# A change to a kernel

A Trainium2 kernel in raw Bass. Each change is traced through the code before it is run; then its result is given, and at the end why.

## The inputs

From the reference program:

~~~python
D_MODEL = 1024
BATCH = 1
SEQ = 128
DEPTH = 1
DEC_BATCH = 1
DEC_SEQ = 128
PAST_LEN = 128
GRID_W = 64
D_S5 = 768
S5_H = 16
N_S5_GROUPS = D_S5 // S5_H
S5_STATE = 64
D_FNET = D_MODEL - D_S5
N_FNET_GROUPS = 4
FNET_GW = D_FNET // N_FNET_GROUPS
N_EXPERTS = 32
TOP_K = 4
D_FF = D_MODEL
SWIGLU_LIMIT = 7.0
SWIGLU_ALPHA = 1.702
RMS_EPS = 1e-6
DT_MIN = 1e-3
DT_MAX = 1e-1
POS_TEMP = 10000.0
kernel_name = 'hymba_s5_fnet_moe_diffusion_step'
_drawn_inputs = setup_inputs
def setup_inputs(seed: int = 0) -> dict:
    key = jax.random.key(seed)
    ks = jax.random.split(key, 32)
    f32 = jnp.float32
    def nrm(k, shape, scale):
        return scale * jax.random.normal(k, shape, f32)
    G, P, H, E, D = N_S5_GROUPS, S5_STATE, S5_H, N_EXPERTS, D_MODEL
    lam_im = jnp.broadcast_to(jnp.pi * jnp.arange(P, dtype=f32), (DEPTH, 2, G, P)) + nrm(ks[7], (DEPTH, 2, G, P), 0.01)
    return {
        'x_prompt': nrm(ks[0], (BATCH, SEQ, D), 1.0),
        'x_sample': nrm(ks[1], (DEC_BATCH, DEC_SEQ, D), 1.0),
        'c': nrm(ks[2], (DEC_BATCH, D), 1.0),
        'state_s5_re': nrm(ks[3], (DEC_BATCH, DEPTH, 2, G, P), 0.3),
        'state_s5_im': nrm(ks[4], (DEC_BATCH, DEPTH, 2, G, P), 0.3),
        'c_ctx': nrm(ks[5], (D,), 1.0),
        'w_ada': nrm(ks[6], (DEPTH, D, 6 * D), D ** -0.5),
        'b_ada': nrm(ks[8], (DEPTH, 6 * D), 0.01),
        'norm1_g': 1.0 + nrm(ks[9], (DEPTH, D), 0.02),
        'w_in': nrm(ks[10], (DEPTH, D, D), D ** -0.5),
        's5_lam_re': -0.5 + nrm(ks[11], (DEPTH, 2, G, P), 0.01),
        's5_lam_im': lam_im,
        's5_log_dt': jax.random.uniform(ks[12], (DEPTH, 2, G), f32, math.log(DT_MIN), math.log(DT_MAX)),
        's5_b_re': nrm(ks[13], (DEPTH, 2, G, P, H), (2 * H) ** -0.5),
        's5_b_im': nrm(ks[14], (DEPTH, 2, G, P, H), (2 * H) ** -0.5),
        's5_c_re': nrm(ks[15], (DEPTH, 2, G, H, P), (2 * P) ** -0.5),
        's5_c_im': nrm(ks[16], (DEPTH, 2, G, H, P), (2 * P) ** -0.5),
        's5_d': nrm(ks[17], (DEPTH, D_S5), 1.0),
        's5_w_glu': nrm(ks[18], (DEPTH, D_S5, D_S5), D_S5 ** -0.5),
        'w_fnet': nrm(ks[19], (DEPTH, N_FNET_GROUPS, FNET_GW, FNET_GW), FNET_GW ** -0.5),
        'w_out': nrm(ks[20], (DEPTH, D, D), D ** -0.5),
        'norm2_g': 1.0 + nrm(ks[21], (DEPTH, D), 0.02),
        'w_router': nrm(ks[22], (DEPTH, D, E), D ** -0.5),
        'b_router': nrm(ks[23], (DEPTH, E), 0.01),
        'w_gate': nrm(ks[24], (DEPTH, E, D, D_FF), D ** -0.5),
        'b_gate': nrm(ks[25], (DEPTH, E, D_FF), 0.01),
        'w_up': nrm(ks[26], (DEPTH, E, D, D_FF), D ** -0.5),
        'b_up': nrm(ks[27], (DEPTH, E, D_FF), 0.01),
        'w_down': nrm(ks[28], (DEPTH, E, D_FF, D), D_FF ** -0.5),
        'b_down': nrm(ks[29], (DEPTH, E, D), 0.01),
        'norm_f_g': 1.0 + nrm(ks[30], (D,), 0.02),
    }
def setup_inputs(seed=0):
    import zlib
    import numpy as np
    out = dict(_drawn_inputs(seed))
    spreads = {}
    factors = {'s5_lam_re': 3.835,
     'b_router': 3.139,
     'b_gate': 8.0,
     'b_up': 8.0,
     'b_down': 8.0,
     'norm_f_g': 2.764}
    for name, (base, spread) in spreads.items():
        noise = np.random.default_rng([zlib.crc32(name.encode()), seed]).standard_normal(out[name].shape)
        drawn = base * np.exp(spread * noise) if base else spread * noise
        out[name] = __import__('jax').numpy.asarray(drawn.astype(out[name].dtype))
    for name, factor in factors.items():
        out[name] = (out[name] * factor).astype(out[name].dtype)
    return out
~~~

## The kernel

This version passes the check below. Parts that the changes do not touch are left out, as marked.

~~~python
import math
from contextlib import ExitStack
import numpy as np
import concourse.bass as bass
from concourse import mybir
F32 = mybir.dt.float32
BF16 = mybir.dt.bfloat16
I32 = mybir.dt.int32
ALU = mybir.AluOpType
ACT = mybir.ActivationFunctionType
AX = mybir.AxisListType
P = 128
D = 1024
L = 128
KD = D // P
CH = 4
NC = L // CH
G = 48
NP = G // 2
HS = 16
ST = 64
DS5 = G * HS
NCT = DS5 // P
TC = 2 * NC
NE = 32
SL_ = 64
NR = NE + 4 * 2 * L // SL_
NRT = NR + 1
HALF = 512
MODW = 256
SPLIT = 8
EPS = 1e-6
TWO_PI = 2.0 * math.pi
C1 = 6.28125
C2 = float(np.float32(np.round((TWO_PI - C1) * 2.0 ** 20) / 2.0 ** 20))
C3 = TWO_PI - C1 - C2
ROUND_MAGIC = 1.5 * 2.0 ** 23
NSLOT = 8
K_ROWS = KD
def pair_slot(e, m):
    return (3 * e + m) % (NSLOT // 2)
_C = {}
# ... lines 43 to 47 left out
CW = _w
def constant_tile():
    t = np.zeros((P, CW), np.float32)
    def put(name, a):
        t[:a.shape[0], _C[name][0]:_C[name][0] + a.shape[1]] = a
# ... lines 53 to 62 left out
    tt = CH * (r % NC) + r // NC
# ... lines 64 to 70 left out
    put("iota", np.tile(np.arange(256.0), (P, 1)))
    put("eye", np.tile(np.eye(NE), (4, 1)))
    return t
def position_table():
    t = np.arange(L)
    q = D // 4
    omega = (np.float32(1.0) / np.float32(10000.0) ** (np.arange(q, dtype=np.float32) / np.float32(q))).astype(np.float32)
    def emb(p):
        a = p.astype(np.float32)[:, None] * omega[None]
        return np.concatenate([np.sin(a), np.cos(a)], -1)
    return np.concatenate([emb(t // 64), emb(t % 64)], -1).astype(np.float32)
def build(nc, cst_d, pos_d, x_prompt, x_sample, c_lat, st_re, st_im, c_ctx, w_ada, b_ada, norm1_g, w_in,
# ... lines 83 to 86 left out
    with ctx:
        BASE = 16512
        SLOT = 4 * D * 4
        RING = BASE
        E_OFF = RING + 3 * SLOT
        W_OFF = RING + 6 * SLOT
        R_OFF = W_OFF + 8 * D * 4
        top = [0]
        def at(name, off, shape, dt=F32):
            n = int(np.prod(shape[1:])) * (2 if dt == BF16 else 4)
            top[0] = max(top[0], off + n)
            return nc.alloc_sbuf_tensor_at(name, shape, dt, offset=off)
# ... lines 99 to 102 left out
        U = at("U", E_OFF + 30720, [P, G, TC])
        DU = at("DU", E_OFF + 30720 + 12288, [P, NP, TC])
# ... lines 105 to 110 left out
        SL = at("SL", W_OFF, [P, 2, 2, NC + 1, G])
# ... lines 112 to 114 left out
        GT = at("GT", R_OFF, [P, G, P])
# ... lines 116 to 119 left out
        h2 = at("h2", R_OFF, [P, 2, D])
        bdn = at("bdn", R_OFF + 8192, [NE, D])
        braw = at("braw", R_OFF + 12288, [96, 2, D])
        MISC = R_OFF + 20480
        T_OFF = R_OFF + 24576
        T = at("T", T_OFF, [P, NP, CH * HS])
        bias3 = at("bias3", T_OFF, [96, 2, D], BF16)
        wrt = at("wrt", T_OFF + 4096, [P, KD, NE])
        G_OFF = T_OFF + 6144
        tmpg = at("tmpg", G_OFF, [P, CH, HS, NP])
        KK = at("KK", G_OFF, [P, 6, 7 * HS])
        tmpc = at("tmpc", G_OFF + 6144, [P, 5, HS, NP])
        SM = G_OFF + 6144 + 7680
        wglu = at("wglu", G_OFF, [P, NCT, DS5])
        X_OFF = G_OFF + 18432
        x_tok = at("x_tok", X_OFF, [P, 2, D])
        mod = at("mod", X_OFF + 8192, [P, 6 * MODW])
        HT_OFF = X_OFF + 8192 + 6144
        hT = at("hT", HT_OFF, [P, KD, 256])
        ycT = at("ycT", HT_OFF, [P, KD, 256])
        CO = HT_OFF + 8192
        cst = at("cst", CO, [P, CW])
# ... lines 142 to 153 left out
        sqj = at("sqj", R_OFF + 12288, [P, D])
        otmp = at("otmp", R_OFF + 10240, [P, HALF])
        g2s = at("g2s", HT_OFF, [P, D])
        gfs = at("gfs", HT_OFF + 4096, [P, D])
        assert top[0] <= 229344, top[0]
        def C(name, rows=slice(None)):
            a, b = _C[name]
            return cst[rows, a:b]
        PT = at("PT", SM, [P, 288])
        natL = at("natL", T_OFF, [96, P])
        natS = at("natS", T_OFF + 512, [96, P])
        natT = at("natT", T_OFF + 1024, [G, 2, ST])
        natD = at("natD", T_OFF + 1536, [NP, 2, CH, HS])
        natCc = at("natCc", T_OFF + 2048, [16, P])
        rawT = at("rawT", T_OFF + 2560, [G, 2])
        rawD = at("rawD", T_OFF + 2592, [NP, 2, HS])
        Ap = at("Ap", SM + 1152, [P, 2, 5, G])
        Fp = at("Fp", SM + 1152 + 1920, [P, 2, CH, G])
        sc = at("sc", T_OFF + 2752, [P, 16, G])
        cT = at("cT", T_OFF + 2752 + 3072, [P, 16])
        Xs = at("Xs", G_OFF, [P, HALF])
        XT = at("XT", G_OFF + 2048, [P, 4, P])
        gcl = at("gcl", G_OFF + 4096, [P, HALF])
        sgm = at("sgm", G_OFF + 6144, [P, HALF])
        upc = at("upc", G_OFF + 8192, [P, HALF])
        acts = at("acts", G_OFF + 10240, [P, HALF])
        actT = at("actT", G_OFF + 12288, [P, 4, P])
        ys = at("ys", G_OFF + 14336, [P, HALF])
        sel = at("sel", G_OFF + 16384, [P, 2, SL_])
        selw = at("selw", G_OFF + 16384 + 512, [P, 2, 2, SL_])
        selb = at("selb", G_OFF + 16384 + 1536, [96, SL_], BF16)
        selT = at("selT", T_OFF + 5120, [P, 2 * P])
        lg = at("lg", MISC, [P, 2, NE])
        m8 = at("m8", MISC + 256, [P, 2, 8])
        gt = at("gt", MISC + 320, [P, 2, NE])
        eq = [at(f"eq{i}", MISC + 576 + 256 * i, [P, 2, NE]) for i in range(2)]
        ex = at("ex", MISC + 1088, [P, 2, NE])
        rank = at("rank", MISC + 1344, [P, 2, NE])
        comb = at("comb", MISC + 1600, [P, 2, NE])
        r1c = at("r1c", MISC + 1856, [P, 8])
        cnt = at("cnt", MISC + 1888, [NE, 8])
        cmp = at("cmp", MISC + 1920, [NE, 52])
        brt_f = at("brt_f", MISC + 2944, [1, 64])
        tbl = at("tbl", MISC + 2144, [1, 160], I32)
        brt = at("brt", MISC + 2784, [1, NE])
        combT = at("combT", T_OFF + 5120, [NE, 256])
        r1 = at("r1", G_OFF + 4096, [96, 2, D])
        ps = ctx.enter_context(nc.psum_tensor("ps", [P, 8, HALF], F32))
        kd_dram = nc.dram_tensor("k_windows", [G * HS, 7 * HS], F32, kind="Internal").ap()
        S = {}
        def sem(name):
            if name not in S:
                S[name] = ctx.enter_context(nc.semaphore(name))
            return S[name]
        NB = 5
        STAGES = (("params", 1), ("B", 4), ("Cc", 4), ("gt0", 6), ("gt1", 6), ("m12", 1),
# ... lines 210 to 219 left out
        def bank(stage, i=0):
            return ps[:, (first[stage] + i) % NB, :]
        def claim(pe, stage, i=0):
            n = first[stage] + i
            if n >= NB:
                pe.wait_ge(bank_drained[n % NB], n // NB)
            return ps[:, n % NB, :]
        def filled(eng, stage, i=0):
            eng.wait_ge(bank_full, first[stage] + i + 1)
            return ps[:, (first[stage] + i) % NB, :]
        def drained(ins, stage, i=0):
            ins.then_inc(bank_drained[(first[stage] + i) % NB], 1)
        OUT = [[ps[:, 2 * tau + dh, :] for dh in range(2)] for tau in range(2)]
        pG, pU, pX, pT = (ps[:, b, :] for b in (4, 5, 6, 7))
        early = [("ada", 0, 0), ("ada", 0, 1), ("ada", 1, 0), ("ada", 1, 1), ("w_in", 0, 0), ("w_in", 0, 1)]
        early += [("ada", j, b) for j in range(2, 6) for b in range(2)]
        early_id = {u: n + 1 for n, u in enumerate(early)}
        early_in = [sem(f"early_in{i}") for i in range(3)]
        early_used = [sem(f"early_used{i}") for i in range(3)]
        def early_wait(eng, unit):
            n = early_id[unit]
            eng.wait_ge(early_in[n % 3], 16 * (n // 3 + (1 if n % 3 else 2)))
            return ring[n % 3]
        def early_release(ins, unit):
            ins.then_inc(early_used[early_id[unit] % 3], 1)
        def mod_bank(j):
            col = (j % 2) * MODW
            return ps[:, 5 if j == 5 else 5 + j // 2, col:col + MODW]
        block = ctx.enter_context(nc.Block())
        def tok_rows(j, s):
            b = (j % 2) * 64 + s * 32
            return slice(b, b + 32), j // 2
        def store_tokens(eng, j):
            for s, t in ((0, y_prompt), (1, y_sample)):
                rows, tau = tok_rows(j, s)
                eng.dma_start(t[0].rearrange("(c j) d -> j c d", j=CH)[j], h2[rows, tau, :]).then_inc(sem("y_out"), 16)
        W6 = [(w_gate, 0), (w_gate, 1), (w_up, 0), (w_up, 1), (w_down, 0), (w_down, 1)]
        UNITS = ("g0", "g1", "u0", "u1", "d0", "d1")
        unit_in = [sem(f"expert_{u}_in") for u in UNITS]
        unit_used = [sem(f"expert_{u}_used") for u in UNITS]
        def halves(w, e, b):
            return w[0, e].rearrange("(b k p) c -> b p k c", b=2, p=P)[b]
        @block.sync
        def _(sp):
            def load(dst, src, s):
                sp.dma_start(dst, src).then_inc(sem(s), 16)
# ... lines 266 to 310 left out
            def first_expert(i):
                if i < 3:
                    last = max(n for n in early_id.values() if n % 3 == i)
                    sp.wait_ge(early_used[i], last // 3 + 1)
                sp.dma_start(ring[i][:, :, :], halves(W6[i][0], 0, W6[i][1])).then_inc(unit_in[i], 16)
# ... lines 316 to 338 left out
            def refill(e, phase, i, done, done_before):
                sp.wait_ge(unit_in[i], 16 * e)
                if i >= 2:
                    sp.wait_ge(unit_used[i - 2], done)
                else:
                    sp.wait_ge(unit_used[i + 4], done_before)
                w = W6[i][0][0].rearrange("e (b k p) c -> e b p k c", b=2, p=P)
                sp.dma_start(ring[2 * pair_slot(phase, i // 2) + i % 2][:, :, :],
                             w[bass.ds(e, 1), W6[i][1]].rearrange("e p k c -> (e p) k c")).then_inc(unit_in[i], 16)
            def first_round(e):
                return sp.value_load(tbl[0:1, bass.ds(e + 2 * NRT, 1)], min_val=1, max_val=NR)
# ... lines 350 to 367 left out
        def scan(eng, chain, parts):
            count = [0]
            last = [0] * len(parts)
            def put(i, ins):
                count[0] += 1
                ins.then_inc(chain, 1)
                last[i] = count[0]
            def settle(i):
                if last[i]:
                    eng.wait_ge(chain, last[i])
# ... lines 378 to 402 left out
            for i in range(len(parts)):
                settle(i)
        def loc_out(copy, b, kb, r):
            for d in range(2):
                o = SL[:, r, d, 1 - d:1 - d + NC, 8 * kb:8 * kb + 8].rearrange("p c x -> p x c")
                ins = copy(o, b[:, d * 256:(d + 1) * 256].rearrange("p (x c) -> p x c", c=NC))
            return ins
        def twice(b):
            return b.rearrange("p (g h) -> p g h", h=HS).unsqueeze(2).broadcast_to([64, 24, 2, HS])
        def zc_view(i):
            return zc[:, :, P * i:P * (i + 1)].rearrange("p j (g h) -> p g j h", h=HS)
        @block.gpsimd
        def _(pool):
            n = [0]
            def link(ins):
                n[0] += 1
                ins.then_inc(sem("pool_chain"), 1)
                pool.wait_ge(sem("pool_chain"), n[0])
# ... lines 421 to 424 left out
            pool.wait_ge(sem("small_in"), 16 * 8)
            pool.tensor_copy(natT[:, :, :], rawT[:, :].unsqueeze(2).broadcast_to([G, 2, ST])).then_inc(sem("nat_rep"), 1)
            pool.tensor_copy(natD[:, :, :, :], rawD[:, :, :].unsqueeze(2).broadcast_to([NP, 2, CH, HS]))\
                .then_inc(sem("nat_rep"), 1)
# ... lines 429 to 478 left out
            pool.sem_inc(sem("bias_rest"), 1)
            pool.tensor_copy(bias3[32:64, :, :], r1[32:64, :, :]).then_inc(sem("bias_second"), 1)
            pool.wait_ge(sem("bias_third"), 1)
            link(pool.tensor_tensor(r1[64:96, :, :], r1[64:96, :, :], bias3[64:96, :, :], ALU.subtract))
            pool.tensor_copy(bias3[64:96, :, :], r1[64:96, :, :]).then_inc(sem("bias_last"), 1)
            pool.wait_ge(sem("bias_second"), 1)
            pool.wait_ge(sem("bias_last"), 1)
            pool.sem_inc(sem("bias_ready"), 1)
        @block.tensor
        def _(pe):
            ident = C("ident")
            def tr(out, src):
                k = src.shape[0]
                return pe.transpose(out, src, ident[0:k, 0:k])
            def full(ins):
                ins.then_inc(bank_full, 1)
# ... lines 495 to 531 left out
            def gt_tables(d):
                pe.wait_ge(sem("gm_ready"), d + 1)
                g = gm[d][:, :, :, :, :].rearrange("p r j h k -> p (r j h) k")
                for i in range(6):
                    b = claim(pe, f"gt{d}", i)
                    for n in range(4):
                        ins = tr(b[:, n * P:(n + 1) * P], g[:, :, 4 * i + n])
                    full(ins)
            def spread(stage, rows):
                for q in range(4):
                    b = claim(pe, stage, q)
                    full(pe.matmul(b[:, 0:MODW], C("ssel", slice(32 * q, 32 * q + 32)), rows[32 * q:32 * q + 32, :],
                                   start=True, stop=True))
# ... lines 545 to 558 left out
            def turn_tokens(stage, src, ready):
                pe.wait_ge(sem(ready), 8)
                for i in range(4):
                    b = claim(pe, stage, i)
                    for k in range(2):
                        for tau in range(2):
                            ins = tr(b[:, k * 256 + tau * P:k * 256 + (tau + 1) * P],
                                     src[:, tau, (2 * i + k) * P:(2 * i + k + 1) * P])
                    full(ins)
# ... lines 568 to 708 left out
            for tau in range(2):
                for dh in range(2):
                    b = claim(pe, "o", 2 * tau + dh)
                    for k in range(KD):
                        ins = pe.matmul(b, ycT[:, k, tau * P:(tau + 1) * P], wout[:, k, dh * HALF:(dh + 1) * HALF],
                                        start=(k == 0), stop=(k == KD - 1))
                    full(ins)
            spread("gs2", mod[:, 4 * MODW:5 * MODW])
            spread("sh2", mod[:, 3 * MODW:4 * MODW])
            mod_chunk(5)
            turn_tokens("h2T", h2, "h2_ready")
            pe.wait_ge(sem("route_in"), 16 * 3)
            pe.wait_ge(sem("h2T_ready"), 4)
            b = claim(pe, "lg")
            for tau in range(2):
                o = b[:, tau * NE:(tau + 1) * NE]
                pe.matmul(o, C("ones", slice(0, 1)), brt[:, :], start=True, stop=False)
                for k in range(KD):
                    ins = pe.matmul(o, hT[:, k, tau * P:(tau + 1) * P], wrt[:, k, :], start=False, stop=(k == KD - 1))
            full(ins)
            pe.wait_ge(sem("gainf_in"), 32)
            pe.wait_ge(sem("mod_rows"), 6)
            for q in range(4):
                rows = slice(32 * q, 32 * q + 32)
                b = claim(pe, "end", q)
                pe.matmul(b[:, 0:MODW], C("ssel", rows), mod[rows, 5 * MODW:6 * MODW], start=True, stop=True)
                full(pe.matmul(b[:, MODW:2 * MODW], C("ssel", rows), gains[rows, 0, :], start=True, stop=True))
            pe.wait_ge(sem("mask_ready"), 1)
            b = claim(pe, "rk")
            pe.matmul(b[:, 0:NE], C("triu"), gt[:, 0, :], start=True, stop=True)
            pe.matmul(b[:, NE:2 * NE], C("ones"), gt[:, 0, :], start=True, stop=False)
            pe.matmul(b[:, NE:2 * NE], C("triu"), gt[:, 1, :], start=False, stop=True)
            for tau in range(2):
                ins = pe.matmul(b[0:NE, 64:65], gt[:, tau, :], C("ones")[:, 0:1], start=(tau == 0), stop=(tau == 1))
            full(ins)
            pe.wait_ge(sem("rounds_ready"), 1)
            b = claim(pe, "cu")
            full(pe.matmul(b[0:NE, 0:1], C("triu", slice(0, NE))[:, 0:NE], cnt[:, 1:2], start=True, stop=True))
            pe.wait_ge(sem("cmp_ready"), 1)
            b = claim(pe, "tb")
            pe.matmul(b[0:1, 0:NRT], C("ones", slice(0, NE))[:, 0:1], cmp[:, 0:NRT], start=True, stop=True)
            pe.matmul(b[0:1, NRT:2 * NRT], cnt[:, 1:2], cmp[:, 0:NRT], start=True, stop=True)
            pe.matmul(b[0:1, 2 * NRT + NE:2 * NRT + NE + 1], cnt[:, 1:2], C("ones", slice(0, NE))[:, 0:1], start=True, stop=True)
            full(pe.matmul(b[0:1, 2 * NRT:2 * NRT + NE], cnt[:, 1:2], C("triu", slice(0, NE))[:, 0:NE],
                           start=True, stop=True))
            pe.wait_ge(sem("comb_ready"), 1)
            b = claim(pe, "cb")
            for tau in range(2):
                ins = tr(b[0:NE, tau * P:(tau + 1) * P], comb[:, tau, :])
            full(ins)
            pe.wait_ge(sem("tables"), 1)
            total = pe.value_load(tbl[0:1, 2 * NRT + NE:2 * NRT + NE + 1], min_val=NE, max_val=NR)
            def gather(r):
                pe.wait_ge(sem("sel_ready"), r + 1)
                for tau in range(2):
                    for dh in range(2):
                        ins = pe.matmul(pX[64 * dh:64 * dh + 64, :], sel[:, tau, :],
                                        h2[:, tau, dh * HALF:(dh + 1) * HALF], start=(tau == 0), stop=(tau == 1),
                                        skip_group_check=True)
                ins.then_inc(sem("gathered"), 1)
            def turn_x(r):
                pe.wait_ge(sem("Xs_ready"), r + 1)
                for n in range(4):
                    ins = tr(pT[:, n * P:(n + 1) * P], Xs[:, n * P:(n + 1) * P])
                ins.then_inc(sem("X_turned"), 1)
            def scatter(r):
                pe.wait_ge(sem("ys_ready"), r + 2)
                pe.wait_ge(sem("selT_ready"), r + 2)
                for tau in range(2):
                    for dh in range(2):
                        rows = slice(64 * dh, 64 * dh + 64)
                        ins = pe.matmul(OUT[tau][dh], selT[rows, tau * P:(tau + 1) * P], ys[rows, :],
                                        start=False, stop=False, skip_group_check=True)
                ins.then_inc(sem("scattered"), 1)
            def expert_round(R, e, phase):
                def w(i):
                    return ring[2 * pair_slot(phase, i // 2) + i % 2]
                pe.wait_ge(sem("XT_ready"), R + 1)
                pe.wait_ge(sem("selb_ready"), R + 1)
                for m, out in ((0, pG), (1, pU)):
                    if m == 1:
                        pe.wait_ge(sem("selT_ready"), R + 1)
                    for fh in range(2):
                        pe.matmul(out[64 * fh:64 * fh + 64, :], selb[:, :], bias3[:, m, fh * HALF:(fh + 1) * HALF],
                                  start=True, stop=False, skip_group_check=True)
                    for k in range(KD):
                        i = 2 * m + k // 4
                        if k % 4 == 0:
                            pe.wait_ge(unit_in[i], 16 * e + 16)
                        for fh in range(2):
                            ins = pe.matmul(out[64 * fh:64 * fh + 64, :], XT[:, k % 4, (k // 4) * 64:(k // 4) * 64 + 64],
                                            w(i)[:, k % 4, fh * HALF:(fh + 1) * HALF], start=False,
                                            stop=(k == KD - 1), skip_group_check=True)
                        if k % 4 == 3:
                            ins.then_inc(unit_used[i], 1)
                    if m == 0:
                        pe.wait_ge(sem("ys_ready"), R + 1)
                        gather(R + 1)
                scatter(R - 1)
                pe.wait_ge(sem("act_ready"), R + 1)
                for n in range(4):
                    ins = tr(pG[:, n * P:(n + 1) * P], acts[:, n * P:(n + 1) * P])
                ins.then_inc(sem("act_turned"), 1)
                turn_x(R + 1)
                pe.wait_ge(sem("selw_ready"), R + 1)
                for tau in range(2):
                    ins = tr(pU[:, tau * P:(tau + 1) * P], selw[:, tau, :, :].rearrange("p a b -> p (a b)"))
                ins.then_inc(sem("sel_turned"), 1)
                pe.wait_ge(sem("actT_ready"), R + 1)
                for k in range(KD):
                    i = 4 + k // 4
                    if k % 4 == 0:
                        pe.wait_ge(unit_in[i], 16 * e + 16)
                    for dh in range(2):
                        ins = pe.matmul(pX[64 * dh:64 * dh + 64, :], actT[:, k % 4, (k // 4) * 64:(k // 4) * 64 + 64],
                                        w(i)[:, k % 4, dh * HALF:(dh + 1) * HALF], start=(k == 0), stop=(k == KD - 1),
                                        skip_group_check=True)
                    if k % 4 == 3:
                        ins.then_inc(unit_used[i], 1)
            gather(0)
            pe.wait_ge(sem("combT_ready"), 1)
            for bb in range(NB):
                pe.wait_ge(bank_drained[bb], len([n for n in range(njobs) if n % NB == bb]))
            for tau in range(2):
                for dh in range(2):
                    ins = pe.matmul(OUT[tau][dh], combT[:, tau * P:(tau + 1) * P], bdn[:, dh * HALF:(dh + 1) * HALF],
                                    start=True, stop=False, skip_group_check=True)
            ins.then_inc(sem("combT_used"), 1)
            turn_x(0)
            pe.wait_ge(sem("bias_ready"), 1)
            def round_start(e):
                return pe.value_load(tbl[0:1, bass.ds(e + 2 * NRT, 1)], min_val=0, max_val=NR)
            with pe.Fori(0, NE // 4) as quad:
                for phase in range(4):
                    e = 4 * quad + phase
                    with pe.Fori(round_start(e), round_start(e + 1)) as R:
# ... lines 845 to 847 left out
        def _(act):
# ... lines 849 to 855 left out
            for i in range(4):
                b = filled(act, "Cc", i)
                ins = act.copy(Ct[:, 4 * i:4 * i + 4, :], b[:, 0:384].rearrange("p (h x) -> p h x", x=96))
                drained(ins, "Cc", i)
            act.wait_ge(bank_drained[(first["Cc"] + 3) % NB], (first["Cc"] + 3) // NB + 1)
            act.sem_inc(sem("Ct_ready"), 4)
            act.wait_ge(sem("pos_added"), 4)
            for tau in range(2):
                act.activation(h_tok[:, tau, :], x_tok[:, tau, :], ACT.Square, accum_out=ss[:, tau:tau + 1])\
                    .then_inc(sem("ss_ready"), 1)
            for d in range(2):
# ... lines 867 to 869 left out
                for i in range(6):
                    b = filled(act, f"gt{d}", i)
                    k = d * NP + 4 * i
                    drained(act.copy(GT[:, k:k + 4, :], b.rearrange("p (k x) -> p k x", x=P)), f"gt{d}", i)
            act.wait_ge(bank_drained[(first["gt1"] + 5) % NB], (first["gt1"] + 5) // NB + 1)
            act.sem_inc(sem("GT_ready"), 12)
            for i in (1, 3):
                b = filled(act, "hT", i)
                ins = act.copy(hT[:, 2 * i:2 * i + 2, :], b.rearrange("p (k x) -> p k x", x=256))
                drained(ins, "hT", i)
                act.wait_ge(bank_drained[(first["hT"] + i) % NB], (first["hT"] + i) // NB + 1)
                act.sem_inc(sem("hT_ready"), 1)
            def copy_signal(dst, src, stage, i, s):
                drained(act.copy(dst, src), stage, i)
                n = first[stage] + i
                act.wait_ge(bank_drained[n % NB], n // NB + 1)
                act.sem_inc(sem(s), 1)
# ... lines 887 to 943 left out
            for tau in range(2):
                act.wait_ge(sem("x2_ready"), 2 * tau + 2)
                act.activation(sqj[:, :], x_tok[:, tau, :], ACT.Square, accum_out=ss[:, tau:tau + 1])\
                    .then_inc(sem("ss_ready"), 1)
                act.wait_ge(sem("ss_ready"), 3 + tau)
# ... lines 949 to 955 left out
            for q in range(4):
                b = filled(act, "end", q)
                act.copy(g2s[:, q * MODW:(q + 1) * MODW], b[:, 0:MODW]).then_inc(sem("g2_ready"), 1)
                copy_signal(gfs[:, q * MODW:(q + 1) * MODW], b[:, MODW:2 * MODW], "end", q, "gainf_ready")
            act.wait_ge(sem("bias_rest"), 1)
            act.copy(bias3[64:96, :, :], r1[64:96, :, :]).then_inc(sem("bias_third"), 1)
            act.wait_ge(sem("tables"), 1)
            total = act.value_load(tbl[0:1, 2 * NRT + NE:2 * NRT + NE + 1], min_val=NE, max_val=NR)
            def empty_x(r):
                act.wait_ge(sem("gathered"), r + 1)
                act.copy(Xs[:, :], pX).then_inc(sem("Xs_ready"), 1)
            empty_x(0)
            with act.Fori(0, total) as R:
                act.wait_ge(sem("gcl_ready"), R + 1)
                act.activation(sgm[:, :], gcl[:, :], ACT.Sigmoid, scale=1.702).then_inc(sem("sgm_ready"), 1)
                empty_x(R + 1)
                act.wait_ge(sem("sel_turned"), R + 1)
                act.copy(selT[:, :], pU[:, 0:2 * P]).then_inc(sem("selT_ready"), 1)
                act.wait_ge(unit_used[5], R + 1)
                act.copy(ys[:, :], pX).then_inc(sem("ys_ready"), 1)
            for tau in range(2):
                act.wait_ge(sem("x3_ready"), 2 * tau + 2)
                act.activation(sqj[:, :], x_tok[:, tau, :], ACT.Square, accum_out=ss[:, tau:tau + 1])\
                    .then_inc(sem("ss_ready"), 1)
                act.wait_ge(sem("ss_ready"), 5 + tau)
            act.wait_ge(sem("ms_ready"), 3)
            act.activation(ss[:, 4:6], ss[:, 2:4], ACT.Sqrt).then_inc(sem("rms_ready"), 1)
            act.wait_ge(sem("y_ready"), 2)
            for j in (2, 3):
# ... lines 985 to 988 left out
        def _(dve):
            n_ = [0]
            def link(ins):
                n_[0] += 1
                ins.then_inc(sem("dve_chain"), 1)
                dve.wait_ge(sem("dve_chain"), n_[0])
            def tt(o, a, b_, op):
                link(dve.tensor_tensor(o, a, b_, op))
            def copy_signal(dst, src, stage, i, s):
                drained(dve.tensor_copy(dst, src), stage, i)
                n = first[stage] + i
                dve.wait_ge(bank_drained[n % NB], n // NB + 1)
                dve.sem_inc(sem(s), 1)
# ... lines 1002 to 1032 left out
            A = lambda r, m: Ap[:, r, m, :]
            tt(A(0, 1), v(4), v(9), ALU.mult)
            tt(A(1, 1), v(4), v(8), ALU.mult)
            def cmul(ore, oim, ar, ai, br, bi, t):
                tt(ore, ar, br, ALU.mult)
                tt(t, ai, bi, ALU.mult)
                tt(ore, ore, t, ALU.subtract)
                tt(oim, ar, bi, ALU.mult)
                tt(t, ai, br, ALU.mult)
                tt(oim, oim, t, ALU.add)
# ... lines 1043 to 1067 left out
            def bbx_fill(d):
                j0 = CH - 1 if d == 0 else 0
                if d == 0:
                    dve.wait_ge(sem("cleared"), 4)
                else:
                    dve.wait_ge(bank_full, first["gt0"] + 6)
                    link(dve.memset(bbx[1][:, :, :, :, :], 0.0))
                for g2 in range(2):
                    rows = slice(64 * g2, 64 * g2 + 64)
                    for r in range(2):
                        link(dve.tensor_copy(bbx[d][rows, :, r, g2, :].rearrange("p k h -> p h k"), gm[d][rows, r, j0, :, :]))
                dve.sem_inc(sem("bbx_ready"), 1)
# ... lines 1080 to 1087 left out
            def norm_scale(nth):
                dve.wait_ge(sem("ss_ready"), 2 * nth)
                link(dve.tensor_scalar(ss[:, 2:4], ss[:, 0:2], 1.0 / D, EPS, ALU.mult, ALU.add))
                dve.sem_inc(sem("ms_ready"), 1)
                dve.wait_ge(sem("rms_ready"), nth)
                link(dve.reciprocal(ss[:, 6:8], ss[:, 4:6]))
            def mod_rows(j, gain=None):
                dve.wait_ge(sem("mod_filled"), (2, 2, 4, 4, 5, 6)[j])
                m = mod[:, j * MODW:(j + 1) * MODW]
                tt(m, mod_bank(j), m, ALU.add)
                if gain is not None:
                    link(dve.scalar_tensor_tensor(out=m, in0=m, scalar=1.0, in1=gains[:, gain, :], op0=ALU.add, op1=ALU.mult))
                dve.sem_inc(sem("mod_rows"), 1)
# ... lines 1101 to 1241 left out
            link(dve.reciprocal(r1c[:, 6:8], r1c[:, 4:6]))
            tt(comb[:, :, :], ex[:, :, :], wide(r1c[:, 6:8].unsqueeze(2)), ALU.mult)
            dve.sem_inc(sem("comb_ready"), 1)
            b = filled(dve, "rk")
            link(dve.tensor_copy(cnt[:, 0:1], b[0:NE, 64:65]))
            link(dve.scalar_tensor_tensor(out=rank[:, :, :], in0=b[:, 0:2 * NE].rearrange("p (t e) -> p t e", e=NE),
                                          scalar=1.0, in1=gt[:, :, :], op0=ALU.add, op1=ALU.mult))
            dve.sem_inc(bank_drained[first["rk"] % NB], 1)
            link(dve.tensor_scalar(rank[:, :, :], rank[:, :, :], -1.0, None, ALU.add))
            link(dve.tensor_scalar(cnt[:, 1:2], cnt[:, 0:1], float(SL_), 1.0, ALU.is_gt, ALU.add))
            for n in range(2, 2 * L // SL_):
                link(dve.scalar_tensor_tensor(out=cnt[:, 1:2], in0=cnt[:, 0:1], scalar=float(n * SL_), in1=cnt[:, 1:2],
                                              op0=ALU.is_gt, op1=ALU.add))
            dve.sem_inc(sem("rounds_ready"), 1)
            b = filled(dve, "cu")
            tt(cnt[:, 4:5], b[0:NE, 0:1], cnt[:, 1:2], ALU.add)
            dve.sem_inc(bank_drained[first["cu"] % NB], 1)
            link(dve.tensor_scalar(cmp[:, 0:NRT], C("iota", slice(0, NE))[:, 0:NRT], cnt[:, 4:5], None, ALU.is_ge))
            dve.sem_inc(sem("cmp_ready"), 1)
            b = filled(dve, "tb")
            link(dve.tensor_scalar(tbl[:, 0:NRT], b[0:1, 0:NRT], float(NE - 1), None, ALU.min))
            tt(brt_f[:, 0:NRT], C("iota", slice(0, 1))[:, 0:NRT], b[0:1, NRT:2 * NRT], ALU.subtract)
            link(dve.tensor_scalar(tbl[:, NRT:2 * NRT], brt_f[:, 0:NRT], float(SL_), None, ALU.mult))
            link(dve.tensor_copy(tbl[:, 2 * NRT:2 * NRT + 1 + NE], b[0:1, 2 * NRT:2 * NRT + 1 + NE]))
            dve.sem_inc(bank_drained[first["tb"] % NB], 1)
            dve.sem_inc(sem("tables"), 1)
            b = filled(dve, "cb")
            link(dve.tensor_copy(combT[:, :], b[0:NE, 0:256]))
            dve.sem_inc(bank_drained[first["cb"] % NB], 1)
            dve.sem_inc(sem("combT_ready"), 1)
            total = dve.value_load(tbl[0:1, 2 * NRT + NE:2 * NRT + NE + 1], min_val=NE, max_val=NR)
            lo = _C["iota"][0]
            def expert_of(r):
                e = dve.value_load(tbl[0:1, bass.ds(r, 1)], min_val=0, max_val=NE - 1)
                base = dve.value_load(tbl[0:1, bass.ds(r + NRT, 1)], min_val=0, max_val=256 - SL_)
                return e, cst[:, bass.ds(base + lo, SL_)]
            def select(r):
                e, slots = expert_of(r)
                for tau in range(2):
                    ins = dve.tensor_scalar(sel[:, tau, :], slots, rank[:, tau, bass.ds(e, 1)], None, ALU.is_equal)
                ins.then_inc(sem("sel_ready"), 1)
                return e
            def select_weighted(r):
                e, slots = expert_of(r)
                for tau in range(2):
                    for n in range(2):
                        ins = dve.tensor_scalar(selw[:, tau, n, :], slots, rank[:, tau, bass.ds(e, 1)],
                                                comb[:, tau, bass.ds(e, 1)], ALU.is_equal, ALU.mult)
                ins.then_inc(sem("selw_ready"), 1)
            def bias_row(e):
                dve.tensor_copy(selb[:, :], cst[0:96, bass.ds(e + _C["eye"][0], 1)].broadcast_to([96, SL_]))\
                    .then_inc(sem("selb_ready"), 1)
            bias_row(select(0))
            dve.memset(ys[:, :], 0.0).then_inc(sem("ys_ready"), 1)
            dve.wait_ge(sem("combT_used"), 1)
            dve.memset(selT[:, :], 0.0).then_inc(sem("selT_ready"), 1)
            dve.wait_ge(sem("X_turned"), 1)
            dve.tensor_copy(XT[:, :, :], pT.rearrange("p (n x) -> p n x", x=P)).then_inc(sem("XT_ready"), 1)
            with dve.Fori(0, total) as R:
                dve.wait_ge(sem("gathered"), R + 1)
                e1 = select(R + 1)
                select_weighted(R)
                dve.wait_ge(unit_used[1], R + 1)
                dve.tensor_scalar(gcl[:, :], pG, 7.0, None, ALU.min).then_inc(sem("gcl_ready"), 1)
                dve.wait_ge(unit_used[3], R + 1)
                dve.tensor_scalar(upc[:, :], pU, 7.0, -7.0, ALU.min, ALU.max).then_inc(sem("upc_ready"), 1)
                dve.wait_ge(sem("upc_ready"), R + 1)
                dve.wait_ge(sem("gcl_ready"), R + 1)
                dve.scalar_tensor_tensor(out=upc[:, :], in0=upc[:, :], scalar=1.0, in1=gcl[:, :], op0=ALU.add,
                                         op1=ALU.mult).then_inc(sem("glin_ready"), 1)
                bias_row(e1)
                dve.wait_ge(sem("glin_ready"), R + 1)
                dve.wait_ge(sem("sgm_ready"), R + 1)
                dve.tensor_tensor(acts[:, :], upc[:, :], sgm[:, :], ALU.mult).then_inc(sem("act_ready"), 1)
                dve.wait_ge(sem("act_turned"), R + 1)
                dve.tensor_copy(actT[:, :, :], pG.rearrange("p (n x) -> p n x", x=P)).then_inc(sem("actT_ready"), 1)
                dve.wait_ge(sem("X_turned"), R + 2)
                dve.tensor_copy(XT[:, :, :], pT.rearrange("p (n x) -> p n x", x=P)).then_inc(sem("XT_ready"), 1)
                dve.wait_ge(sem("sel_turned"), R + 1)
            dve.wait_ge(sem("scattered"), total + 1)
            dve.wait_ge(sem("g2_ready"), 4)
            for tau in range(2):
                for dh in range(2):
                    tt(Xs[:, :], OUT[tau][dh], g2s[:, dh * HALF:(dh + 1) * HALF], ALU.mult)
                    x = x_tok[:, tau, dh * HALF:(dh + 1) * HALF]
                    tt(x, x, Xs[:, :], ALU.add)
                    dve.sem_inc(sem("x3_ready"), 1)
            norm_scale(3)
            dve.wait_ge(sem("gainf_ready"), 4)
            for tau in range(2):
                link(dve.scalar_tensor_tensor(out=h2[:, tau, :], in0=x_tok[:, tau, :], scalar=ss[:, 6 + tau:7 + tau],
                                              in1=gfs[:, :], op0=ALU.mult, op1=ALU.mult))
                dve.sem_inc(sem("y_ready"), 1)
_INS = ['x_prompt', 'x_sample', 'c', 'state_s5_re', 'state_s5_im', 'c_ctx', 'w_ada', 'b_ada', 'norm1_g', 'w_in',
        's5_lam_re', 's5_lam_im', 's5_log_dt', 's5_b_re', 's5_b_im', 's5_c_re', 's5_c_im', 's5_d', 's5_w_glu',
        'w_fnet', 'w_out', 'norm2_g', 'w_router', 'b_router', 'w_gate', 'b_gate', 'w_up', 'b_up', 'w_down',
        'b_down', 'norm_f_g']
_OUTS = [(1, L, D), (1, L, D), (1, 1, 2, G, ST), (1, 1, 2, G, ST)]
def kernel(**inputs):
    import concourse.bacc as bacc
    from concourse.bass_utils import run_bass_kernel_spmd
    nc = bacc.Bacc("TRN2", target_bir_lowering=False, num_devices=1)
    arrays, args = {}, []
    for name, a in [("constants", constant_tile()), ("positions", position_table())] + \
# ... lines 1346 to 1348 left out
        args.append(nc.dram_tensor(f"in_{name}", a.shape, mybir.dt.from_np(a.dtype), kind="ExternalInput").ap())
    for i, shape in enumerate(_OUTS):
        args.append(nc.dram_tensor(f"out_{i}", shape, F32, kind="ExternalOutput").ap())
# ... lines 1352 to 1355 left out
~~~

## The check

Each version is built for the chip and then run in the instruction-level simulator with its race detector on. The run must end, and the outputs must be finite and agree with the reference within bounds. A version can fail by a data race, a semaphore race, a deadlock, NaN or inf, wrong values, a read of memory that it has not written, or a refusal by the build. The simulator fills memory that was never written with NaN and refuses most reads of bytes that still belong to an earlier tile.

## Change 1, to the kernel above

~~~diff
--- before.py
+++ after.py
@@ -23,10 +23,11 @@
 NCT = DS5 // P
 TC = 2 * NC
 NE = 32
-SL_ = 64
+SL_ = 32
 NR = NE + 4 * 2 * L // SL_
 NRT = NR + 1
 HALF = 512
+QU = D // 4
 MODW = 256
 SPLIT = 8
 EPS = 1e-6
@@ -171,17 +172,17 @@
         Fp = at("Fp", SM + 1152 + 1920, [P, 2, CH, G])
         sc = at("sc", T_OFF + 2752, [P, 16, G])
         cT = at("cT", T_OFF + 2752 + 3072, [P, 16])
-        Xs = at("Xs", G_OFF, [P, HALF])
-        XT = at("XT", G_OFF + 2048, [P, 4, P])
-        gcl = at("gcl", G_OFF + 4096, [P, HALF])
-        sgm = at("sgm", G_OFF + 6144, [P, HALF])
-        upc = at("upc", G_OFF + 8192, [P, HALF])
-        acts = at("acts", G_OFF + 10240, [P, HALF])
-        actT = at("actT", G_OFF + 12288, [P, 4, P])
-        ys = at("ys", G_OFF + 14336, [P, HALF])
-        sel = at("sel", G_OFF + 16384, [P, 2, SL_])
-        selw = at("selw", G_OFF + 16384 + 512, [P, 2, 2, SL_])
-        selb = at("selb", G_OFF + 16384 + 1536, [96, SL_], BF16)
+        Xs = at("Xs", G_OFF, [P, QU])
+        XT = at("XT", G_OFF + 1024, [P, 2, P])
+        gcl = at("gcl", G_OFF + 2048, [P, QU])
+        sgm = at("sgm", G_OFF + 3072, [P, QU])
+        upc = at("upc", G_OFF + 4096, [P, QU])
+        acts = at("acts", G_OFF + 5120, [P, QU])
+        actT = at("actT", G_OFF + 6144, [P, 2, P])
+        ys = at("ys", G_OFF + 7168, [P, QU])
+        sel = at("sel", G_OFF + 8192, [P, 2, SL_])
+        selw = at("selw", G_OFF + 8192 + 256, [P, 2, 4, SL_])
+        selb = at("selb", G_OFF + 8192 + 1280, [96, SL_], BF16)
         selT = at("selT", T_OFF + 5120, [P, 2 * P])
         lg = at("lg", MISC, [P, 2, NE])
         m8 = at("m8", MISC + 256, [P, 2, 8])
@@ -192,10 +193,10 @@
         comb = at("comb", MISC + 1600, [P, 2, NE])
         r1c = at("r1c", MISC + 1856, [P, 8])
         cnt = at("cnt", MISC + 1888, [NE, 8])
-        cmp = at("cmp", MISC + 1920, [NE, 52])
-        brt_f = at("brt_f", MISC + 2944, [1, 64])
-        tbl = at("tbl", MISC + 2144, [1, 160], I32)
-        brt = at("brt", MISC + 2784, [1, NE])
+        cmp = at("cmp", MISC + 1920, [NE, 68])
+        brt_f = at("brt_f", MISC + 3008, [1, 68])
+        tbl = at("tbl", MISC + 2208, [1, 168], I32)
+        brt = at("brt", MISC + 2880, [1, NE])
         combT = at("combT", T_OFF + 5120, [NE, 256])
         r1 = at("r1", G_OFF + 4096, [96, 2, D])
         ps = ctx.enter_context(nc.psum_tensor("ps", [P, 8, HALF], F32))
@@ -229,8 +230,9 @@
             return ps[:, (first[stage] + i) % NB, :]
         def drained(ins, stage, i=0):
             ins.then_inc(bank_drained[(first[stage] + i) % NB], 1)
-        OUT = [[ps[:, 2 * tau + dh, :] for dh in range(2)] for tau in range(2)]
-        pG, pU, pX, pT = (ps[:, b, :] for b in (4, 5, 6, 7))
+        OUT = [[ps[:, dq, tau * QU:(tau + 1) * QU] for dq in range(4)] for tau in range(2)]
+        pG, pU, pX, pY = (ps[:, b, 0:QU] for b in (4, 5, 6, 7))
+        pA, pS, pT = (ps[:, b, QU:2 * QU] for b in (4, 5, 6))
         early = [("ada", 0, 0), ("ada", 0, 1), ("ada", 1, 0), ("ada", 1, 1), ("w_in", 0, 0), ("w_in", 0, 1)]
         early += [("ada", j, b) for j in range(2, 6) for b in range(2)]
         early_id = {u: n + 1 for n, u in enumerate(early)}
@@ -761,23 +763,23 @@
             def gather(r):
                 pe.wait_ge(sem("sel_ready"), r + 1)
                 for tau in range(2):
-                    for dh in range(2):
-                        ins = pe.matmul(pX[64 * dh:64 * dh + 64, :], sel[:, tau, :],
-                                        h2[:, tau, dh * HALF:(dh + 1) * HALF], start=(tau == 0), stop=(tau == 1),
+                    for dq in range(4):
+                        ins = pe.matmul(pX[32 * dq:32 * dq + 32, :], sel[:, tau, :],
+                                        h2[:, tau, dq * QU:(dq + 1) * QU], start=(tau == 0), stop=(tau == 1),
                                         skip_group_check=True)
                 ins.then_inc(sem("gathered"), 1)
             def turn_x(r):
                 pe.wait_ge(sem("Xs_ready"), r + 1)
-                for n in range(4):
+                for n in range(2):
                     ins = tr(pT[:, n * P:(n + 1) * P], Xs[:, n * P:(n + 1) * P])
                 ins.then_inc(sem("X_turned"), 1)
             def scatter(r):
                 pe.wait_ge(sem("ys_ready"), r + 2)
                 pe.wait_ge(sem("selT_ready"), r + 2)
                 for tau in range(2):
-                    for dh in range(2):
-                        rows = slice(64 * dh, 64 * dh + 64)
-                        ins = pe.matmul(OUT[tau][dh], selT[rows, tau * P:(tau + 1) * P], ys[rows, :],
+                    for dq in range(4):
+                        rows = slice(32 * dq, 32 * dq + 32)
+                        ins = pe.matmul(OUT[tau][dq], selT[rows, tau * P:(tau + 1) * P], ys[rows, :],
                                         start=False, stop=False, skip_group_check=True)
                 ins.then_inc(sem("scattered"), 1)
             def expert_round(R, e, phase):
@@ -786,42 +788,39 @@
                 pe.wait_ge(sem("XT_ready"), R + 1)
                 pe.wait_ge(sem("selb_ready"), R + 1)
                 for m, out in ((0, pG), (1, pU)):
-                    if m == 1:
-                        pe.wait_ge(sem("selT_ready"), R + 1)
-                    for fh in range(2):
-                        pe.matmul(out[64 * fh:64 * fh + 64, :], selb[:, :], bias3[:, m, fh * HALF:(fh + 1) * HALF],
+                    for fq in range(4):
+                        pe.matmul(out[32 * fq:32 * fq + 32, :], selb[:, :], bias3[:, m, fq * QU:(fq + 1) * QU],
                                   start=True, stop=False, skip_group_check=True)
                     for k in range(KD):
                         i = 2 * m + k // 4
                         if k % 4 == 0:
                             pe.wait_ge(unit_in[i], 16 * e + 16)
-                        for fh in range(2):
-                            ins = pe.matmul(out[64 * fh:64 * fh + 64, :], XT[:, k % 4, (k // 4) * 64:(k // 4) * 64 + 64],
-                                            w(i)[:, k % 4, fh * HALF:(fh + 1) * HALF], start=False,
+                        for fq in range(4):
+                            ins = pe.matmul(out[32 * fq:32 * fq + 32, :], XT[:, k % 2, (k // 2) * 32:(k // 2) * 32 + 32],
+                                            w(i)[:, k % 4, fq * QU:(fq + 1) * QU], start=False,
                                             stop=(k == KD - 1), skip_group_check=True)
                         if k % 4 == 3:
                             ins.then_inc(unit_used[i], 1)
                     if m == 0:
-                        pe.wait_ge(sem("ys_ready"), R + 1)
                         gather(R + 1)
                 scatter(R - 1)
                 pe.wait_ge(sem("act_ready"), R + 1)
-                for n in range(4):
-                    ins = tr(pG[:, n * P:(n + 1) * P], acts[:, n * P:(n + 1) * P])
+                for n in range(2):
+                    ins = tr(pA[:, n * P:(n + 1) * P], acts[:, n * P:(n + 1) * P])
                 ins.then_inc(sem("act_turned"), 1)
                 turn_x(R + 1)
                 pe.wait_ge(sem("selw_ready"), R + 1)
                 for tau in range(2):
-                    ins = tr(pU[:, tau * P:(tau + 1) * P], selw[:, tau, :, :].rearrange("p a b -> p (a b)"))
+                    ins = tr(pS[:, tau * P:(tau + 1) * P], selw[:, tau, :, :].rearrange("p a b -> p (a b)"))
                 ins.then_inc(sem("sel_turned"), 1)
                 pe.wait_ge(sem("actT_ready"), R + 1)
                 for k in range(KD):
                     i = 4 + k // 4
                     if k % 4 == 0:
                         pe.wait_ge(unit_in[i], 16 * e + 16)
-                    for dh in range(2):
-                        ins = pe.matmul(pX[64 * dh:64 * dh + 64, :], actT[:, k % 4, (k // 4) * 64:(k // 4) * 64 + 64],
-                                        w(i)[:, k % 4, dh * HALF:(dh + 1) * HALF], start=(k == 0), stop=(k == KD - 1),
+                    for dq in range(4):
+                        ins = pe.matmul(pY[32 * dq:32 * dq + 32, :], actT[:, k % 2, (k // 2) * 32:(k // 2) * 32 + 32],
+                                        w(i)[:, k % 4, dq * QU:(dq + 1) * QU], start=(k == 0), stop=(k == KD - 1),
                                         skip_group_check=True)
                     if k % 4 == 3:
                         ins.then_inc(unit_used[i], 1)
@@ -830,9 +829,9 @@
             for bb in range(NB):
                 pe.wait_ge(bank_drained[bb], len([n for n in range(njobs) if n % NB == bb]))
             for tau in range(2):
-                for dh in range(2):
-                    ins = pe.matmul(OUT[tau][dh], combT[:, tau * P:(tau + 1) * P], bdn[:, dh * HALF:(dh + 1) * HALF],
-                                    start=True, stop=False, skip_group_check=True)
+                for dq in range(4):
+                    ins = pe.matmul(OUT[tau][dq], combT[:, tau * P:(tau + 1) * P], bdn[:, dq * QU:(dq + 1) * QU],
+                                    start=(tau == 0), stop=False, skip_group_check=True)
             ins.then_inc(sem("combT_used"), 1)
             turn_x(0)
             pe.wait_ge(sem("bias_ready"), 1)
@@ -970,9 +969,9 @@
                 act.activation(sgm[:, :], gcl[:, :], ACT.Sigmoid, scale=1.702).then_inc(sem("sgm_ready"), 1)
                 empty_x(R + 1)
                 act.wait_ge(sem("sel_turned"), R + 1)
-                act.copy(selT[:, :], pU[:, 0:2 * P]).then_inc(sem("selT_ready"), 1)
+                act.copy(selT[:, :], pS).then_inc(sem("selT_ready"), 1)
                 act.wait_ge(unit_used[5], R + 1)
-                act.copy(ys[:, :], pX).then_inc(sem("ys_ready"), 1)
+                act.copy(ys[:, :], pY).then_inc(sem("ys_ready"), 1)
             for tau in range(2):
                 act.wait_ge(sem("x3_ready"), 2 * tau + 2)
                 act.activation(sqj[:, :], x_tok[:, tau, :], ACT.Square, accum_out=ss[:, tau:tau + 1])\
@@ -1284,9 +1283,9 @@
             def select_weighted(r):
                 e, slots = expert_of(r)
                 for tau in range(2):
-                    for n in range(2):
-                        ins = dve.tensor_scalar(selw[:, tau, n, :], slots, rank[:, tau, bass.ds(e, 1)],
-                                                comb[:, tau, bass.ds(e, 1)], ALU.is_equal, ALU.mult)
+                    ins = dve.tensor_scalar(selw[:, tau, :, :], slots.unsqueeze(1).broadcast_to([P, 4, SL_]),
+                                            rank[:, tau, bass.ds(e, 1)], comb[:, tau, bass.ds(e, 1)],
+                                            ALU.is_equal, ALU.mult)
                 ins.then_inc(sem("selw_ready"), 1)
             def bias_row(e):
                 dve.tensor_copy(selb[:, :], cst[0:96, bass.ds(e + _C["eye"][0], 1)].broadcast_to([96, SL_]))\
@@ -1314,18 +1313,17 @@
                 dve.wait_ge(sem("sgm_ready"), R + 1)
                 dve.tensor_tensor(acts[:, :], upc[:, :], sgm[:, :], ALU.mult).then_inc(sem("act_ready"), 1)
                 dve.wait_ge(sem("act_turned"), R + 1)
-                dve.tensor_copy(actT[:, :, :], pG.rearrange("p (n x) -> p n x", x=P)).then_inc(sem("actT_ready"), 1)
+                dve.tensor_copy(actT[:, :, :], pA.rearrange("p (n x) -> p n x", x=P)).then_inc(sem("actT_ready"), 1)
                 dve.wait_ge(sem("X_turned"), R + 2)
                 dve.tensor_copy(XT[:, :, :], pT.rearrange("p (n x) -> p n x", x=P)).then_inc(sem("XT_ready"), 1)
                 dve.wait_ge(sem("sel_turned"), R + 1)
             dve.wait_ge(sem("scattered"), total + 1)
             dve.wait_ge(sem("g2_ready"), 4)
             for tau in range(2):
-                for dh in range(2):
-                    tt(Xs[:, :], OUT[tau][dh], g2s[:, dh * HALF:(dh + 1) * HALF], ALU.mult)
-                    x = x_tok[:, tau, dh * HALF:(dh + 1) * HALF]
-                    tt(x, x, Xs[:, :], ALU.add)
-                    dve.sem_inc(sem("x3_ready"), 1)
+                o = h2[:, tau, :].rearrange("p (q c) -> p q c", q=4)
+                tt(o, ps[:, 0:4, tau * QU:(tau + 1) * QU], g2s[:, :].rearrange("p (q c) -> p q c", q=4), ALU.mult)
+                tt(x_tok[:, tau, :], x_tok[:, tau, :], h2[:, tau, :], ALU.add)
+                dve.sem_inc(sem("x3_ready"), 2)
             norm_scale(3)
             dve.wait_ge(sem("gainf_ready"), 4)
             for tau in range(2):
~~~

### Trace

1. Hunks in order.
 - Constants: `SL_ = 32`, so NR = 32 + 1024/32 = 64 and NRT = 65; QU = 256.
 - Round buffers move: Xs G_OFF+0, XT +1024, gcl +2048, sgm +3072, upc +4096, acts +5120, actT +6144, ys +7168, sel +8192, selw +8448, selb +9472.
 - MISC: cmp 68 wide, brt_f, tbl and brt moved.
 - PSUM: OUT[tau][dq] is bank dq, half tau. pG/pA share bank 4, pU/pS bank 5, pX/pT bank 6; pY is in bank 7.
 - PE: gather, turn_x, scatter and expert_round work in quarters. The `selT_ready` wait before m == 1 and the `ys_ready` wait before gather are removed. OUT starts only at tau 0.
 - ACT: selT is copied from pS, ys from pY.
 - DVE: selw in one broadcast op per tau, actT from pA, and the final multiply goes through h2 with `x3_ready` +2.

2. Do the tables fit? cmp ends at 1920+272 = 2192, below tbl at 2208. tbl needs 2*65+33 = 163 words of 168 and ends at 2880. brt ends at 3008 and brt_f at 3280, below 4096. The base reaches 7*32 = 224 = 256-32, so the slice stays inside iota. The count loop runs n = 2..7, giving at most 8 rounds per expert. These fit.

3. Is the quartered layout consistent? Xs row 32*dq+s, column c holds X[s, 256*dq+c]. After two transposes, XT[p, n, 32*dq+s] is feature 256*dq+128*n+p, that is k = 2*dq+n. The code reads `XT[:, k % 2, (k // 2) * 32 ...]`: k = 0 gives (0, 0), k = 3 gives (1, 32), k = 7 gives (1, 96). The weights use k%4 in unit k//4. actT has the same form. selw has four copies of 32 slots, so selT rows 32*dq..+32 match ys rows. Values agree.

4. Are the written-bits right in OUT? For dq = 0..3, tau 0 has start=True over 128 partitions, clearing the whole bank. tau 1 has start=False on columns 256:512 with clear bits, so it overwrites. Scatter then adds in both halves. In scatter, row tile dq writes only bank dq, so two row tiles never share a bank. Transposes into pA, pS and pT clear bits in banks whose lower-half groups are closed at that time. This holds.

5. The removed `ys_ready` wait before gather(R+1): does anything protect pX? pX now has one reader, empty_x(R). turn_x(R) on PE waited for `Xs_ready` >= R+1 before the round began. The DVE read of pT in bank 6 is covered by `XT_ready` >= R+1. pY is rewritten only after scatter(R-1), which waits `ys_ready` >= R+1. Bank 6 and bank 7 close.

6. The removed `selT_ready` wait before m == 1: in round R, PE writes pU in bank 5, quadrants 0..3. ACT's `act.copy(selT[:, :], pS)` of round R-1 reads bank 5 columns 256:512. Which wait orders them? PE has waited for `XT_ready` and `selb_ready` (DVE signals not downstream of that copy), `sel_ready` R+2 (DVE, likewise) and unit_in. `Xs_ready` R+1 is signalled on ACT before that copy. The first wait covering it is `selT_ready` R+1 in scatter(R-1), after the pU matmuls. The bytes are disjoint, but the bank and quadrants are the same, and the Trainium skill's PSUM page says such accesses collide even at different columns. So the bank is unguarded. In practice the whole down projection and the gate projection lie between, so a real overlap is unlikely; a checker that works on ordering by bank would report it, and one by bytes would not.

7. Moved buffers against old tenants of the G_OFF area. `r1 = at("r1", G_OFF + 4096, [96, 2, D])` occupies G_OFF+4096..12288 on partitions 0..95. In the old layout, the buffers written before the expert loop were Xs (+0), XT (+2048..4096), ys (+14336), sel (+16384) and selb (+17920): all outside r1. gcl, sgm, upc and acts lay inside r1 but are first written in the loop, from results of PE matmuls after `pe.wait_ge(sem("bias_ready"), 1)`.
 Now ys is +7168..8192, sel +8192..8448 and selb +9472..9536, all inside r1.

8. When are these first written? Before the loop, DVE runs `bias_row(select(0))`, then `dve.memset(ys[:, :], 0.0)`. select(0) writes sel on 128 partitions and bias_row writes selb on 96. The waits printed before them on DVE are the fills of "rk", "cu", "tb" and "cb", its own chain and what the value loads need. The `combT_used` wait comes after the ys memset.

9. When is r1 finished? Pool does `link(pool.tensor_tensor(r1[64:96, :, :], r1[64:96, :, :], bias3[64:96, :, :], ALU.subtract))` and then `pool.tensor_copy(bias3[64:96, :, :], r1[64:96, :, :])` signalling `bias_last`; only then does it raise `bias_ready`. Before that it waits `bias_third`, which ACT raises after `act.copy(bias3[64:96, :, :], r1[64:96, :, :])`, which itself follows the "end" copies. Also `pool.tensor_copy(bias3[32:64...], r1[32:64...])` reads r1.
 Does any printed edge lead from these to DVE before select(0)? PE's "rk" to "cb" jobs wait for `mask_ready`, `rounds_ready`, `cmp_ready` and `comb_ready`, plus bank drains. Claims may order DVE after ACT's drains of "end", but ACT's r1 copy comes after the last of those drains. PE waits `bias_ready` only after turn_x(0). ACT's `tables` wait is behind its r1 copy, but DVE does not wait on ACT for select(0). So nothing printed orders DVE's writes after the last r1 accesses.

10. Could the unseen DVE lines (before comb_ready) wait on `bias_ready`? The printed code puts that wait on PE just before the loop, where the old layout needed it. Even an unseen wait that orders part of the bias work would have to cover bias_last. For example, with Pool's subtract still running over r1[64:96], DVE's sel write to +8192 on partitions 64..95 hits the same bytes. If it lands between, bias3's third row group would also hold a wrong residual. This is a genuine byte overlap, unlike step 6.

11. Remaining places. XT at +1024 and Xs at +0 are clear of r1. selw (+8448..9472) is written in the loop by select_weighted(R) after `gathered` >= R+1. For R = 0 that is gather(0), before PE's bias_ready wait; however DVE first waits `X_turned`, which turn_x(0) also raises before bias_ready. So selw and the second sel write are equally unprotected. The final multiply reads banks 0..3 after `scattered`; h2's last gather precedes it on PE. `x3_ready` reaches 2 and 4, matching `2 * tau + 2`.

12. Ranking: the byte overlap of sel, selb and ys with r1 comes first in time, before the expert loop, and lacks an ordering edge in the printed lines. The bank 5 gap in rounds 1 onward is second and possible only under a bank-level check. Arithmetic and capacities hold. The forecast is a data race in SBUF between DVE's pre-loop writes and the bias splitting in r1.

Verdict before the run: it fails with a data race (chance of passing: 10 in 100).

### Result

The version failed with a data race.

~~~text
RaceCondition: Single-core race (core 0)
WRITE(sel_129) without proper synchronization with prior op READ(r1_148) which is Pool instruction #171, but this WRITE is only synchronized with Pool instructions through #168.
Prior Instruction I-849 :  PL TensorCopy out=[dt.bfloat16@bias3_83_set+65536:[[2048, 32], [1, 2048]]] in=[dt.float32@r1_148_set+65536:[[2048, 32], [1, 2048]]]  update:S[bias_second]++1
Current Instruction I-4342 : DVE TensorScalarPtr out=[dt.float32@sel_129_set:[[64, 128], [1, 32]]] in=[dt.float32@cst_93_set:R[DVE_tmp_4347][[1568, 128], [1, 32]], dt.float32@rank_139_set:R[DVE_tmp_4351][[64, 128], [1, 1]]] op0=AluOpType.is_equal reverse0=False op1=AluOpType.bypass reverse1=False apply_transpose=False is_tensor_scalar_addr=False is_scalar_tensor_tensor=False is_tensor_tensor_scan=False negate_second_output=False 
~~~

## Trying a fix

Steps 7 to 9 found it: DVE I-4342 writes `sel_129` before `bias_last`; Pool #171 (I-849) reads `r1_148` and raises `bias_second`, while DVE knows Pool only through #168. Moving ys, sel, selw and selb clear of r1 suffices. Step 6's bank 5 wait also returns.

~~~diff
--- before.py
+++ after.py
@@ -180,8 +180,8 @@
         acts = at("acts", G_OFF + 5120, [P, QU])
         actT = at("actT", G_OFF + 6144, [P, 2, P])
-        ys = at("ys", G_OFF + 7168, [P, QU])
-        sel = at("sel", G_OFF + 8192, [P, 2, SL_])
-        selw = at("selw", G_OFF + 8192 + 256, [P, 2, 4, SL_])
-        selb = at("selb", G_OFF + 8192 + 1280, [96, SL_], BF16)
+        ys = at("ys", G_OFF + 14336, [P, QU])
+        sel = at("sel", G_OFF + 16384, [P, 2, SL_])
+        selw = at("selw", G_OFF + 16384 + 512, [P, 2, 4, SL_])
+        selb = at("selb", G_OFF + 16384 + 1536, [96, SL_], BF16)
         selT = at("selT", T_OFF + 5120, [P, 2 * P])
         lg = at("lg", MISC, [P, 2, NE])
@@ -789,4 +789,6 @@
                 pe.wait_ge(sem("selb_ready"), R + 1)
                 for m, out in ((0, pG), (1, pU)):
+                    if m == 1:
+                        pe.wait_ge(sem("selT_ready"), R + 1)
                     for fq in range(4):
                         pe.matmul(out[32 * fq:32 * fq + 32, :], selb[:, :], bias3[:, m, fq * QU:(fq + 1) * QU],
~~~

The four buffers return to start offsets that passed before, beyond r1's end at G_OFF+12288, and selb still ends below +18432. gcl, upc, acts and actT stay gated by `bias_ready` through PE. The restored `selT_ready` count of R + 1 comes from the previous ACT round, so it adds no cycle. What remains is a hidden fault in the quartered PSUM layout or in the moved XT and MISC tables, whose older tenants are partly left out. Chance of passing: 84 in 100.

The patched version passed the check.

The run confirms the new offsets and the restored wait together; it does not show that moving the buffers alone "suffices", and the patched version was not run on a chip. The patch cures the overlap and gives up the compact placement and one removed wait. "comes from the previous ACT round" fails at R = 0, where DVE's `selT` memset raises `selT_ready`. "writes `sel_129` before `bias_last`" also says more than the message, which shows only that nothing orders the write after Pool #171. No other printed place needs mending.

## Why change 1 failed

The deciding rule is that accesses to the same bytes by two engines, at least one of them a write, need an order; it comes from the message and from the Trainium skill's overview, which says engines run in parallel, ordered only by semaphores. In the first kernel placement alone protected these lines: `ys` started at +14336 and `sel` at +16384, past r1's end. A chip could be harmed too: a `sel` write landing before Pool's read would corrupt `bias3`.

The trace in hindsight. The forecast was right. Steps 7 to 9 decided it; step 10 illustrated the harm on rows 64..95, while the reported pair is on rows 32..63. One detail of step 6 is false: "The first wait covering it is `selT_ready` R+1". In `scatter(R-1)` the `ys_ready` wait at R+1 comes first, and ACT's `ys` copy follows its `selT` copy in a FIFO queue; both waits still come after the pU matmuls. Step 11's "equally unprotected" is also false: `turn_x(0)` waits for `Xs_ready`, which ACT raises after its own `r1` copy, so by `X_turned` the `selw` and second `sel` writes are ordered after that copy and after `bias_rest`, and only Pool's `r1` accesses after `bias_rest` stay unordered. Step 6's bank 5 gap was in the version that failed, but the message does not concern it and no run shown tests it alone; the patched version lacks it, since `pe.wait_ge(sem("selT_ready"), R + 1)` is back before the pU matmuls. The doubt in step 10 about left-out DVE lines is settled: none of them orders DVE after the reported Pool copy.

To carry over. When buffers at hand-set offsets are repacked after shrinking, compare each new byte range with every other buffer in the region, and for each new overlap find the wait that puts the new tenant's first write after the old tenant's last read or write. When a PSUM bank is split between two uses in the same quadrants, check that some wait, direct or through other engines, orders each PE write after another engine's read of the other half.
